# A change to a kernel

A Trainium2 kernel in Tile. Each change is traced through the code before it is run; then its result is given, and at the end why.

## The inputs

From the reference program:

~~~python
D_MODEL = 2048
BATCH = 1
SEQ = 512
DEPTH = 1
HEAD_DIM = 128
A_Q_HEADS = 8
A_KV_HEADS = 2
A_GROUP = A_Q_HEADS // A_KV_HEADS
WINDOW = 128
A_BLOCK = 128
B_HEADS = 8
GRID_W = 64
WIN_H = 8
WIN_W = 16
Q_COL_BLOCK = 16
K_COL_SPAN = Q_COL_BLOCK + WIN_W
D_FF = 5632
CONV_W = 3
ROPE_THETA = 10000.0
EPS = 1e-6
NEG = -1e30
A_Q_DIM = A_Q_HEADS * HEAD_DIM
A_KV_DIM = A_KV_HEADS * HEAD_DIM
B_DIM = B_HEADS * HEAD_DIM
IN_SPLITS = [A_Q_DIM, A_KV_DIM, A_KV_DIM, B_DIM, B_DIM, B_DIM, D_MODEL, D_MODEL]
IN_COLS = sum(IN_SPLITS)
kernel_name = "hybrid_window_gqa_natten_convglu"
_drawn_inputs = setup_inputs
def setup_inputs(seed: int = 0) -> dict:
    key = jax.random.key(seed)
    ks = jax.random.split(key, 20)
    f32 = jnp.float32
    def nrm(k, shape, scale):
        return jax.random.normal(k, shape, f32) * scale
    L = DEPTH
    return {
        "x": jax.random.normal(ks[0], (BATCH, SEQ, D_MODEL), f32),
        "norm_mix": 1.0 + nrm(ks[1], (L, D_MODEL), 0.02),
        "w_in": nrm(ks[2], (L, D_MODEL, IN_COLS), D_MODEL ** -0.5),
        "a_q_norm": 1.0 + nrm(ks[3], (L, HEAD_DIM), 0.02),
        "a_k_norm": 1.0 + nrm(ks[4], (L, HEAD_DIM), 0.02),
        "a_sink": nrm(ks[5], (L, A_Q_HEADS), 0.5),
        "b_q_norm": 1.0 + nrm(ks[6], (L, HEAD_DIM), 0.02),
        "b_k_norm": 1.0 + nrm(ks[7], (L, HEAD_DIM), 0.02),
        "b_rpb": nrm(ks[8], (L, B_HEADS, 2 * WIN_H - 1, 2 * WIN_W - 1), 0.1),
        "w_branch_a": nrm(ks[9], (L, A_Q_DIM, D_MODEL), A_Q_DIM ** -0.5),
        "w_branch_b": nrm(ks[10], (L, B_DIM, D_MODEL), B_DIM ** -0.5),
        "w_out": nrm(ks[11], (L, D_MODEL, D_MODEL), D_MODEL ** -0.5),
        "norm_ffn": 1.0 + nrm(ks[12], (L, D_MODEL), 0.02),
        "w_up": nrm(ks[13], (L, D_MODEL, 2 * D_FF), D_MODEL ** -0.5),
        "conv_w": nrm(ks[14], (L, CONV_W, 2 * D_FF), CONV_W ** -0.5),
        "conv_b": nrm(ks[15], (L, 2 * D_FF), 0.01),
        "w_down": nrm(ks[16], (L, D_FF, D_MODEL), D_FF ** -0.5),
    }
def setup_inputs(seed=0):
    import zlib
    import numpy as np
    out = dict(_drawn_inputs(seed))
    spreads = {}
    factors = {'norm_mix': 8.0,
     'a_q_norm': 8.0,
     'a_k_norm': 8.0,
     'a_sink': 8.0,
     'b_q_norm': 8.0,
     'b_k_norm': 8.0,
     'b_rpb': 6.726,
     'norm_ffn': 3.904,
     'conv_b': 7.769}
    for name, (base, spread) in spreads.items():
        noise = np.random.default_rng([zlib.crc32(name.encode()), seed]).standard_normal(out[name].shape)
        drawn = base * np.exp(spread * noise) if base else spread * noise
        out[name] = __import__('jax').numpy.asarray(drawn.astype(out[name].dtype))
    for name, factor in factors.items():
        out[name] = (out[name] * factor).astype(out[name].dtype)
    return out
~~~

## The kernel

This version passes the check below. Parts that the changes do not touch are left out, as marked.

~~~python
import math
from collections import deque
from contextlib import ExitStack
from functools import partial
import concourse.bass as bass
import concourse.tile as tile
from concourse import mybir
from concourse.masks import make_identity
from concourse._compat import with_exitstack
F32 = mybir.dt.float32
F32R = mybir.dt.float32r
AF = mybir.ActivationFunctionType
ALU = mybir.AluOpType
AX = mybir.AxisListType
PSUM = bass.MemoryType.PSUM
P = 128
D = 2048
S = 512
NT = S // P
KD = D // P
D_FF = 5632
HD = 128
EPS = 1e-6
ISQ = 1.0 / math.sqrt(HD)
KEPT = (("gffn", 16), ("conv_w", 264), ("conv_b", 88))
SMALLS = (("gqb", 1), ("gkb", 1), ("sink", 8), ("gqa", 128), ("gka", 128),
          ("cos", 256), ("sin", 256), ("mask_a", 384))
N_SLOTS, N_EXTRA, N_P, N_TR, N_QR, AHEAD = 56, 8, 8, 4, 7, 400
FILL, EDGE, WARM = 124, 120, 8
FIRST_HEAD, BETWEEN_HEADS, AHEAD_OF_ROWS = 24, 9.5, 5
READY = (2, 4, 6, 9, 12, 15, 16, 16)
LOADS = 1, 2, 3, 5, 6, 7, 8, 9
FORMS = 2, 0, 1, 4, 3, 6, 5
LAST_ORDER = 0, 5, 3, 4, 2, 6, 1
SPLITS_0 = {(0, 0): (3, 4), (0, 1): (5,), (0, 2): (6, 0), (0, 4): (1,), (0, 5): (2,),
            (1, 0): (3,), (1, 1): (4,), (1, 2): (5,), (1, 3): (6,)}
SPLITS = 3, 4, 5, 7, 8, 9, 10, 11
AHEAD_OF_SPLITS = 5, 6, 7, 9, 10, 11, 12
C_QA, C_KVA, C_QB, C_KB, C_VB, C_GA, C_GB = 0, 1024, 1536, 2560, 3584, 4608, 6656
# ... lines 40 to 46 left out
):
    nc = tc.nc
    pool = lambda name, bufs, **kw: ctx.enter_context(tc.tile_pool(name=name, bufs=bufs, **kw))
    const = pool("const", 1)
    small = pool("small", 4)
    fill = pool("fill", 1)
    big = pool("big", 1)
    pool("edge", 1, side="right").tile([P, EDGE], F32, tag="edge", name="edge")
    opened = {name: ExitStack() for name in ("inner", "loads", "rest")}
    def open_(stack, name, **kw):
        return opened[stack].enter_context(
            tc.tile_pool(name=name, bufs=1, reuse_waits="tile", **kw))
    ffn = {"a": pool("wa", 1), "b": open_("inner", "wb"), "q": open_("inner", "q1")}
    tmp = {"p": open_("inner", "tmp1"), "n": 3}
    ffn["f"], ffn["bufs"], ffn["width"] = open_("loads", "f1", side="right"), 4, 7
    ffn["ahead"], ffn["limit"] = 1, -1
    extra = open_("loads", "extra", side="right")
    att = {}
    first_banks = pool("pmm", 4, space=PSUM)
    more_banks = open_("inner", "pmm1", space=PSUM)
    banks = {"mm": deque([first_banks] * 4 + [more_banks] * 4)}
    def slot(dt=F32):
        return big.tile([P, S], dt, tag="s", name="s", bufs=N_SLOTS)
    def sums_slot(j):
        if j >= N_EXTRA // 4:
            return slot(F32R)
        return extra.tile([P, S], F32R, tag="e", name="e", bufs=N_EXTRA)
    def scratch():
        return tmp["p"].tile([P, S], F32, tag="t", name="t", bufs=tmp["n"])
    def bank(tag):
        banks[tag].rotate(-1)
        bufs = 4 if tag == "mm" else N_TR
        return banks[tag][-1].tile([P, S], F32, tag=tag, name=tag, bufs=bufs)
    def dma(dst, src):
        tc.keep_in_program_order(nc.sync.dma_start(dst, src))
    def mm(o, l, r, start, stop):
        return nc.tensor.matmul(
            o, l, r, start=start, stop=stop, skip_group_check=True).ins
    gmix = const.tile([P, KD], F32, tag="gmix", name="gmix")
    tc.keep_in_program_order(nc.scalar.dma_start(gmix, norm_mix))
    warm = const.tile([P, 1], F32, tag="warm", name="warm")
    nc.vector.memset(warm, 0.0)
    ident = const.tile([P, P], F32, tag="ident", name="ident")
    make_identity(nc, ident)
    mhalf = const.tile([P, 16], F32, tag="mhalf", name="mhalf")
    nc.gpsimd.memset(mhalf, -0.5)
    ones = const.tile([P, P], F32, tag="ones", name="ones")
    nc.gpsimd.memset(ones, 1.0)
    idle = bank("mm")
    for _ in range(WARM):
        nc.tensor.matmul(idle[:, :P], ones, ones, start=True, stop=True)
    nsink = const.tile([P, 8], F32, tag="nsink", name="nsink")
    n_kept = sum(width for _, width in KEPT)
    smalls = const.tile([P, n_kept], F32, tag="smalls", name="smalls")
    fill.tile([P, FILL], F32, tag="fill", name="fill")
    part = {}
    def parts_of(held, names):
        at = 0
        for name, width in names:
            part[name] = held[:, at:at + width]
            at += width
    parts_of(smalls, KEPT)
    gffn, cb = part["gffn"], part["conv_b"]
    cw = part["conv_w"].rearrange("p (f w) -> p f w", w=3)
    def load_masks():
        masks = att["rows"].tile([P, 1184], F32, tag="masks", name="masks")
        dma(masks[:, :small_in.shape[1] - n_kept], small_in[:, n_kept:])
        parts_of(masks, SMALLS)
        for name in ("cos", "sin"):
            part[name] = part[name].rearrange("p (t f) -> p t f", t=NT)
        nc.vector.tensor_scalar(nsink, part["sink"], -1.0, None, op0=ALU.mult)
        nc.vector.tensor_scalar(part["gqb"], part["gqb"], ISQ, None, op0=ALU.mult)
        nc.vector.tensor_scalar(part["gqa"], part["gqa"], -1.0, None, op0=ALU.mult)
    steps, units, queue = [], [], deque()
    at = {"load": 0, "sums": 0, "prep": 0, "use": 0}
    keep = tc.keep_in_program_order
    def step(layout, w, cols, acts, evac, k0=0, nk=KD, before=None, pre=None, post=None):
        steps.append(partial(run_step, layout, nk, acts, evac, before, pre, post))
        for k in range(k0, k0 + nk, 2):
            rows = w[k * P:(k + 2) * P]
            units.append(Tiles(
                [rows[:, c:c + n].rearrange("(b p) n -> p b n", p=P) for c, n in cols], len(units)))
    def ready(phase, d):
        while at[phase] < len(units) and at[phase] <= min(at["use"] + d, ffn["limit"]):
            at[phase] += 1
            yield units[at[phase] - 1]
    def load_units(d):
        for u in ready("load", d):
            u.load()
    def prep_to(n, hooks=((), (), ()), **kw):
        for i in range(at["prep"], min(n, ffn["limit"]) + 1):
            load_units(i - at["use"])
            units[i].prep(*hooks, **kw)
            hooks = (), (), ()
            at["prep"] += 1
        run_all(*hooks)
    def run_all(*hooks):
        for works in hooks:
            for work in works:
                work()
# ... lines 147 to 162 left out
    def next_unit():
        u = units[at["use"]]
        at["use"] += 1
        return u
    def run_queued(n):
        with tc.high_priority(offset=AHEAD):
            for _ in range(min(n, len(queue))):
                queue.popleft()()
    timeline, clock = [], {"slot": 0}
    def plan(slot, work, *args):
        timeline.append((slot, len(timeline), partial(work, *args)))
    def run_planned(until):
        timeline.sort()
        with tc.high_priority(offset=AHEAD):
            while timeline and timeline[0][0] <= until:
                timeline.pop(0)[2]()
    def behind_unit():
        return tc.issue_after(last["pe"])
    def run_step(layout, nk, acts, evac, before, pre, post):
        if pre:
            pre()
        kpb, outs = 2, 4
        ps = [bank("mm") for _ in range(outs)]
        def product(u, o, a, k, n=slice(0, S)):
            ah, al = acts[k]
            c = slice(o * P, (o + 1) * P)
            if layout == "f":
                lh, ll, rh, rl = u.hi[:, a, c], u.lo[:, a, c], ah[:, n], al[:, n]
            else:
                lh, ll, rh, rl = ah[:, c], al[:, c], u.hi[:, a, n], u.lo[:, a, n]
            mm(ps[o][:, n], lh, rh, k == n.start == 0, False)
            mm(ps[o][:, n], lh, rl, False, False)
            last["pe"] = mm(ps[o][:, n], ll, rh, False, k == nk - 1)
        for kb in range(nk // kpb):
            if before:
                before(kb)
            u = next_unit()
            advance()
# ... lines 201 to 205 left out
            for o in range(outs):
# ... lines 207 to 209 left out
                for a in range(kpb):
                    product(u, o, a, kb * kpb + a)
                if kb == nk // kpb - 1:
                    with tc.high_priority(offset=2 * AHEAD if timeline else 0):
                        evac(o, ps[o])
        if post:
            post()
    last = {}
    def split(src, alloc=slot, g=None):
        hi, lo = alloc(F32R), alloc(F32R)
        if g is None:
            nc.scalar.copy(hi, src)
            nc.vector.tensor_tensor(lo, src, hi.bitcast(F32), ALU.subtract)
        else:
            last["act"] = nc.scalar.activation(hi, src, AF.Copy, scale=g).ins
            last["dve"] = nc.vector.scalar_tensor_tensor(
                lo, src, g, hi.bitcast(F32), op0=ALU.mult, op1=ALU.subtract).ins
        return hi, lo
    def rs_from(ss, n, count, by, eps):
        nc.vector.tensor_scalar(ss, ss, by / count, eps, op0=ALU.mult, op1=ALU.add)
        nc.gpsimd.tensor_tensor(ss, ss, mhalf[:, :n], ALU.pow)
    def square_sum(name, k, src):
        if k == 0:
            sq = sums[name] = (
                slot() if name == "m" else tmp["p"].tile([P, S], F32, tag="sq", name="sq", bufs=1))
            nc.scalar.activation(sq, src, AF.Square)
        else:
            one = scratch()
            nc.scalar.activation(one, src, AF.Square)
            nc.vector.tensor_tensor(sums[name], sums[name], one, ALU.add)
    def row_factor(name):
        sq, b = sums[name], bank("tr" if "tr" in banks else "mm")
        for t in range(NT):
            with tc.issue_after(last["pe"]):
                nc.tensor.matmul(b[:, t:t + 1], sq[:, t * P:(t + 1) * P], ones[:, :1],
                                 start=True, stop=True)
        rs = const.tile([P, NT], F32, tag="rs" + name, name="rs")
        nc.vector.tensor_scalar(rs, b[:, :NT], 1.0 / D, EPS, op0=ALU.mult, op1=ALU.add)
        if name == "m":
            for by in (1, HD):
                rows["eps", by] = const.tile([P, NT], F32, tag=f"eps{by}", name="eps")
                nc.vector.tensor_scalar(rows["eps", by], rs, by * EPS, None, op0=ALU.mult)
        nc.gpsimd.tensor_tensor(rs, rs, mhalf[:, :NT], ALU.pow)
        def spread():
            diagonal = scratch()
            for t in range(NT):
                d = diagonal[:, t * P:(t + 1) * P]
                nc.vector.tensor_scalar(d, ident, rs[:, t:t + 1], None, op0=ALU.mult)
            with tc.issue_after(last["pe"]):
                nc.tensor.matmul(b, ones, diagonal, start=True, stop=True)
            row = const.tile([P, S], F32, tag="row", name="row")
            nc.scalar.copy(row, b)
            return rs, row
        return spread
    hT, h2T, rows, sums = [], [], {}, {}
    xt, squared, stage_ends = [], [], []
    def load_xT(n):
        for k in range(len(xt), len(xt) + n):
            xt.append(slot() if k < KD - 2 else scratch())
            dma(xt[k], x_t[k * P:(k + 1) * P])
    def first_loads():
        ffn["limit"] = stage_ends[0]
        load_xT(1)
        units[0].load(pieces=2)
        keep(nc.scalar.activation(warm, warm, AF.Square))
        at["load"] = 1
        split_first = lambda: hT.append(split(xt[0], g=gmix[:, :1]))
        prep_to(0, ((split_first,),), pieces=2)
        load_xT(1)
        prep_to(1)
        load_xT(4)
    def split_hT(kb):
        done = len(hT)
        for k in range(done, READY[kb]):
            hT.append(split(xt[k], g=gmix[:, k:k + 1]))
        load_xT(min(READY[min(kb + 3, 7)] , KD) - len(xt))
        if kb == 5:
            dma(smalls, small_in[:, :n_kept])
            ffn["ahead"] = 4
        with tc.issue_after(last["act"]), tc.issue_after(last["dve"]):
            for k in range(len(squared), done):
                squared.append(square_sum("m", k, xt[k]))
    def load_row(src, queue=nc.sync):
        raw = att["rows"].tile([P, 4, HD], F32, tag="qr", name="qr", bufs=N_QR)
        keep(queue.dma_start(raw.rearrange("p h d -> p (h d)"), src))
        return raw
    def head_square(raw, nh, t, sums, by, eps, whole):
        sq = scratch().rearrange("p (h d) -> p h d", d=HD)
        rs = sums[:, t, :nh]
        if whole:
            nc.scalar.activation(sq[:, :nh], raw[:, :nh], AF.Square)
            nc.vector.tensor_reduce(rs, sq[:, :nh], AX.X, ALU.add)
        for h in range(0 if whole else nh):
            nc.scalar.activation(sq[:, h], raw[:, h], AF.Square, accum_out=rs[:, h:h + 1])
        rs_from(rs, nh, HD, by, eps)
    def head_norm(raw, nh, t, sums):
        nc.vector.tensor_tensor(
            raw[:, :nh], raw[:, :nh],
            sums[:, t, :nh].unsqueeze(2).to_broadcast([P, nh, HD]), ALU.mult)
    def rotary(raw, nh, g, t):
        nc.vector.tensor_tensor(
            raw[:, :nh], raw[:, :nh], g.unsqueeze(1).to_broadcast([P, nh, HD]), ALU.mult)
        r4 = raw.rearrange("p h (two f) -> p h two f", two=2)[:, :nh]
        a = scratch().rearrange("p (h two f) -> p h two f", two=2, f=HD // 2)[:, :nh]
        b = scratch().rearrange("p (h two f) -> p h two f", two=2, f=HD // 2)[:, :nh]
        cs = part["cos"][:, t].unsqueeze(1).unsqueeze(1).to_broadcast([P, nh, 2, HD // 2])
        sn = part["sin"][:, t].unsqueeze(1).unsqueeze(1).to_broadcast([P, nh, 2, HD // 2])
        nc.vector.tensor_tensor(a, r4, cs, ALU.mult)
        nc.vector.tensor_tensor(b, r4, sn, ALU.mult)
        nc.vector.tensor_tensor(r4[:, :, 0], a[:, :, 0], b[:, :, 1], ALU.subtract)
        nc.vector.tensor_tensor(r4[:, :, 1], a[:, :, 1], b[:, :, 0], ALU.add)
    def heads_T(tiles, h, g=None, grid=False):
        b = bank("tr")
        bv = b.rearrange("p (c r) -> p r c", r=8)
        for t in range(NT):
            o = bv[:, 2 * t:2 * t + 2] if grid else b[:, t * P:(t + 1) * P]
            with behind_unit():
                nc.tensor.transpose(o, tiles[t][:, h], ident)
        return split(b, g=g)
    class Rows:
        def __init__(self, src, nh, first, every, g=None, on_row=None, scaled=False, queue=nc.sync):
            self.src, self.nh, self.g, self.on_row, self.scaled = src, nh, g, on_row, scaled
            self.queue = queue
            self.tiles, self.loaded = [None] * NT, [None] * NT
            self.sums = small.tile([P, NT, 4], F32, tag="rq", name="rq", bufs=5)
            for t in range(NT):
                plan(first + every * t - AHEAD_OF_ROWS, self.load, t)
                plan(first + every * t, self.work, t)
        def load(self, t):
            self.loaded[t] = load_row(self.src[:, t], self.queue)
        def work(self, t):
            raw, nh = self.loaded[t], self.nh
            if self.on_row:
                self.on_row(t, raw)
            by = HD if self.scaled else 1
            head_square(raw, nh, t, self.sums, by,
                        EPS if self.g is None else rows["eps", by][:, t:t + 1], self.g is None)
            if not self.scaled:
                head_norm(raw, nh, t, self.sums)
            if self.g is not None:
                rotary(raw, nh, part[self.g], t)
            self.tiles[t] = raw
    def split_rows(vh, vl, src, rs):
        nc.scalar.activation(vh, src, AF.Copy, scale=rs)
        nc.vector.scalar_tensor_tensor(
            vl, src, rs, vh.bitcast(F32), op0=ALU.mult, op1=ALU.subtract)
    dram = pool("dram", 1, space=bass.MemoryType.DRAM)
    out_a = [dram.tile([P, S], F32, name=f"out_a{h}") for h in range(8)]
    out_b = [dram.tile([P, S], F32, name=f"out_b{h}") for h in range(8)]
    raw_v = [dram.tile([S, S], F32, name=f"raw_v{i}") for i in range(2)]
    raw_rs = dram.tile([S, 1], F32, name="raw_rs")
    raw_a = [dram.tile([P, NT, S], F32, name=f"raw_a{i}") for i in range(3)]
    raw_b = [dram.tile([P, NT, S], F32, name=f"raw_b{p}") for p in range(4)]
    def project_v(half, **kw):
        by_row = raw_v[half].rearrange("(c r) n -> r c n", r=8)
        def evac(t, ps):
            if t % 2 == 0:
                held["v"] = quad("u")
            o = held["v"][:, t % 2]
            nc.scalar.copy(o, ps)
            for r in range(2):
                nc.gpsimd.dma_start(by_row[2 * t + r], o[64 * r:64 * r + 64])
        step("t", w_in, [(C_VB + half * S, S)], hT, evac, **kw)
    def by_chunks(rows):
        return rows[64:448].rearrange("(i p) n -> p i n", p=P), rows[448:], rows[:64]
    def load_chunks(dst, rows, queue):
        for o, x in zip((dst[:, 1:], dst[:64, 0], dst[64:, 0]), by_chunks(rows)):
            keep(queue.dma_start(o, x))
    def scale_of_chunks():
        rs = rows["rs"]
        for b in range(2):
            nc.gpsimd.dma_start(
                raw_rs.rearrange("(c t b) n -> b c (t n)", t=NT, b=2)[b], rs[64 * b:64 * b + 64])
        rows["rs_v"] = const.tile([P, 4, 1], F32, tag="rs_v", name="rs_v")
        load_chunks(rows["rs_v"], raw_rs, nc.gpsimd)
    def project_b(pair, **kw):
        def evac(t, ps):
            o = scratch()
            nc.scalar.activation(o, ps, AF.Copy, scale=rows["rs"][:, t:t + 1])
            nc.scalar.dma_start(raw_b[pair][:, t], o)
        step("t", w_in, [(C_QB + pair * 256, 256), (C_KB + pair * 256, 256)], hT, evac,
             **kw)
    def heads_b(pair):
# ... lines 393 to 395 left out
        def load_v():
            held_v.append(att["rows"].tile([P, 4, 256], F32, tag="v", name="v", bufs=1))
            c = pair % 2 * 256
            load_chunks(held_v[0], raw_v[pair // 2][:, c:c + 256], nc.gpsimd)
        def head_v(h):
            x = held_v[0][:, :, h * HD:(h + 1) * HD]
            nc.vector.tensor_tensor(
                x, x, rows["rs_v"].to_broadcast([P, 4, HD]), ALU.mult)
            hi, lo = v[h] = slot(F32R), slot(F32R)
            hi, lo = (o.rearrange("p (i d) -> p i d", d=HD) for o in (hi, lo))
            nc.scalar.copy(hi, x)
            nc.vector.tensor_tensor(lo, x, hi.bitcast(F32), ALU.subtract)
        plan(first - 19, load_v)
        def head(dst, i, h, g):
            dst[i] = heads_T(r.tiles, h, part[g], grid=True)
# ... lines 411 to 418 left out
        def row_v(t, raw):
            if t % 2 == 0:
                vh.append(slot(F32R))
                vl.append(slot(F32R))
            half = slice((t % 2) * 256, (t % 2) * 256 + 256)
            split_rows(vh[-1][:, half], vl[-1][:, half],
                       raw[:, 2:].rearrange("p h d -> p (h d)"), rows["rs"][:, t:t + 1])
        def head(r, dst, h):
            dst[h] = heads_T(r.tiles, h)
# ... lines 428 to 437 left out
    BANDS = tuple(
        (max(0, j - 1) * P, (min(4, j + 2) - max(0, j - 1)) * P, 0, S, 0) for j in range(4))
    WINDOWS = (0, 256, 0, 192, 64), (64, 256, 0, S, 0), (192, 256, 0, S, 0), (256, 256, 64, S, 0)
    BAND_CHUNKS = tuple(
        (max(0, i - 1), 1, [i * P - BANDS[j][0] for j in range(max(0, i - 1), min(4, i + 2))])
        for i in range(4))
    WINDOW_CHUNKS = (0, 3, (0, P)), (0, 1, (P, 0)), (1, 1, (P, 0)), (2, 1, (P, 0))
    BAND_GROUPS, WINDOW_GROUPS = ((0, 3), (1,), (2,)), ((0, 1), (2, 3))
    class Head:
        def __init__(self, dst, at, q, k, v_at, add_bias, spans, chunks, groups, sink=None, grid=False):
            self.dst, self.q, self.k, self.v_at, self.add_bias = dst, q, k, v_at, add_bias
            self.spans, self.chunks, self.groups = spans, chunks, groups
            self.sink, self.grid, self.p, self.live, self.b = sink, grid, [], [], {}
            for n in range(2):
                plan(at + 1.5 * n, self.scores, 2 * n)
            at += BETWEEN_HEADS + 0.75
            for n in range(len(groups)):
                plan(at + 2.5 * n, self.turn, n)
                plan(at + 2.5 * n + 4, self.values, n)
        def small(self, name):
            return small.tile([P, 4], F32, tag=name, name=name)
        def scores(self, first):
# ... lines 460 to 462 left out
            for j in (first, first + 1):
# ... lines 464 to 472 left out
                s = att["p"].tile([P, 384], F32, tag="p", name="p", bufs=N_P)
# ... lines 474 to 496 left out
        def turn(self, n):
# ... lines 498 to 505 left out
            ph, pl = (
                att["heads"].tile([P, S], F32R, tag=tag, name=tag, bufs=2) for tag in ("ph", "pl"))
# ... lines 508 to 510 left out
        def values(self, n):
# ... lines 512 to 527 left out
            res = att["heads"].tile([P, S], F32, tag="o", name="o", bufs=2)
# ... lines 529 to 534 left out
    def head_b(h, at, q, k, v, i):
        held_bias = {}
        def load_bias():
            held_bias["b"] = att["heads"].tile([P, 640], F32, tag="bias", name="bias", bufs=2)
            dma(held_bias["b"], bias_b[:, h * 640:(h + 1) * 640])
        def add_bias(j, k0, n, ps, s, least):
            off = (0, 192, 192, 448)[j]
            nc.vector.tensor_tensor_reduce(
                s, ps, held_bias["b"][:, off:off + n], scale=-1.0, scalar=3e38,
                op0=ALU.add, op1=ALU.min, accum_out=least)
# ... lines 545 to 548 left out
    def head_a(h, at, q, k, v, scale, i):
        g = h // 4
        def add_bias(j, k0, n, ps, s, least):
            off = k0 - j * P + P
            nc.vector.tensor_tensor_reduce(
                s, ps, part["mask_a"][:, off:off + n], scale=scale[:, j, i:i + 1],
                scalar=nsink[:, h:h + 1], op0=ALU.add, op1=ALU.min, accum_out=least)
        def v_at(kt):
            c = (kt % 2) * 256 + g * P
            return v[0][kt // 2][:, c:c + P], v[1][kt // 2][:, c:c + P]
        Head(out_a[h], at, lambda: q[i], lambda: k[g], v_at, add_bias,
             BANDS, BAND_CHUNKS, BAND_GROUPS, sink=h)
    early, under_way, windows = deque(), deque(), []
    class Product:
        def __init__(self, w, first, kept, turn):
            self.w, self.first, self.turn = w, first, turn
            self.kept = dram.tile([P, 4, 256], F32, name=f"sums{first}") if kept else None
            self.made = self.ahead = False
        def load(self):
            self.ahead = self.made
            f = self.f = load_tile()
            dma(f[:, 0:2], self.w[:, 1])
            if self.ahead:
                dma(f[:, 2], self.w[:, 0, 0])
                dma(f[:, 3:], self.kept)
            else:
                dma(f[:, 2:4], self.w[:, 0])
        def sums(self):
            if self.ahead:
                return []
            f = self.f
            add = lambda *args: keep(nc.vector.tensor_tensor(*args, ALU.add))
            return [
                lambda: add(f[:, 4:2:-1], f[:, 1:3],
                            f[:, 3].unsqueeze(1).to_broadcast([P, 2, 256])),
                lambda: add(f[:, 6], f[:, 3], f[:, 1]),
                lambda: add(f[:, 5], f[:, 6], f[:, 0])]
        def sums_ahead(self):
            k, (a, b) = self.kept, (self.w[:, i] for i in range(2))
            twice = lambda v: v.unsqueeze(1).to_broadcast([P, 2, 256])
            add = partial(nc.gpsimd.dma_start, accum_op=ALU.add)
            yield nc.gpsimd.dma_start(k[:, 0:2], a)
            yield add(k[:, 0:2], self.w[:, :, 1])
            yield nc.gpsimd.dma_start(k[:, 2:4], twice(k[:, 0]))
            yield add(k[:, 2:4], twice(b[:, 1]))
            yield add(k[:, 2], b[:, 0])
            self.made = True
        def prep_alone(self):
            run_all(carried)
            carried.clear()
            ffn["limit"] -= 1
            self.parts = [None] * 7
            for f in LAST_ORDER:
                src, o = self.f[:, FORMS[f]], slot(F32R)
                keep(nc.scalar.copy(o[:, :256], src))
                keep(nc.vector.tensor_tensor(
                    o[:, 256:], src, o[:, :256].bitcast(F32), ALU.subtract))
                self.parts[f] = o[:, :256], o[:, 256:]
        def prep(self, *hooks):
            forms = []
            for b, (tag, n) in enumerate((("a", 4), ("b", 3))):
                run_all(hooks[b])
                at = 28 if self.turn and b else 16
                hi, lo = (
                    ffn[tag].tile(
# ... lines 614 to 623 left out
    def load_tile():
        return ffn["f"].tile(
            [P, ffn["width"], 256], F32, tag="f", name="f", bufs=ffn["bufs"])
    def make_early():
        u = at["use"]
        for begun, steps_ahead in [*under_way]:
            if (u - begun) % 2:
                continue
            step_ahead = next(steps_ahead, None)
            if step_ahead is None:
                under_way.remove((begun, steps_ahead))
            else:
                keep(step_ahead)
        if early and any(a <= u < b and (u - a) % n == 0 for a, b, n in windows):
            under_way.append((u, early.popleft().sums_ahead()))
    def quad(tag):
        return ffn["q"].tile([P, 2, S], F32, tag=tag, name=tag, bufs=2)
    def form_sums(src):
        y = src.rearrange("p j (t n) -> p (j t) n", t=2)
        one, two = (scratch().rearrange("p (t n) -> p t n", t=2) for _ in range(2))
        t = one[:, 0], one[:, 1], two[:, 0], two[:, 1]
        keep(nc.vector.tensor_tensor(
            one, y[:, 3::-3], y[:, 1].unsqueeze(1).to_broadcast([P, 2, 256]), ALU.subtract))
        keep(nc.vector.tensor_tensor(t[2], t[0], y[:, 0], ALU.add))
        keep(nc.vector.tensor_tensor(t[3], t[2], y[:, 2], ALU.subtract))
        return y, one, two
    def forms(src):
        y, one, two = form_sums(src)
        all_ = y[:, 0], y[:, 2], two[:, 1], one[:, 1], one[:, 0], two[:, 0], y[:, 3]
        res = [slot(F32R) for _ in all_]
        for i in (0, 1, 6, 4, 3, 5, 2):
            v, o = all_[i], res[i]
            nc.scalar.copy(o[:, :256], v)
            nc.vector.tensor_tensor(o[:, 256:], v, o[:, :256].bitcast(F32), ALU.subtract)
        return [(o[:, :256], o[:, 256:]) for o in res]
    def products(w, pairs, acts, evac, before=None, after=None, kept=(), total=None, layout="f", final=None):
        n, ps = len(pairs), []
        def product(u, i, f, ms=range(2)):
            (wh, wl), (ah, al) = u.parts[f], acts[i][f]
            for m in ms:
                o, s = ps[f][:, m * 256:(m + 1) * 256], slice(m * P, (m + 1) * P)
                lh, ll, rh, rl = (
                    (wh[:, s], wl[:, s], ah, al) if layout == "f" else
                    (ah[:, s], al[:, s], wh, wl))
                mm(o, lh, rh, i == m == 0, False)
                mm(o, lh, rl, False, False)
                last["pe"] = mm(o, ll, rh, False, i == n - 1 and m == 1)
# ... lines 671 to 699 left out
    class Tiles:
        at = 0, 32
        def __init__(self, w, first):
            self.w, self.first = w, first
        def load(self, pieces=1):
            self.f = load_tile()[:, :4]
            view, c = self.f.rearrange("p (b c) n -> p b (c n)", b=2), 0
            for w in self.w:
                n = w.shape[-1]
                if pieces == 1:
                    dma(view[:, :, c:c + n], w)
                else:
                    for queue, b, d, e in (
                            (nc.sync, 0, 0, 256), (nc.scalar, 0, 256, 512), (nc.sync, 1, 0, 512)):
                        keep(queue.dma_start(view[:, b, d:e], w[:, b, d:e]))
                c += n
        def sums(self):
            return []
        def prep(self, *hooks, pieces=1):
            hi, lo = (
                ffn["a"].tile(
# ... lines 721 to 735 left out
        at = 16, 16
    def tiles_by_halves(w, pairs, acts, evac, before=None, after=None):
# ... lines 738 to 763 left out
    def combine(ps, evac, total=None):
# ... lines 765 to 768 left out
        add = lambda *args: keep(nc.vector.tensor_tensor(*args))
        four = low[:, :, right] if total is None else v()
        def one():
            keep(nc.scalar.copy(p1, q1))
            add(top[:, :, left], q2, p1, ALU.add)
            keep(nc.scalar.copy(four, q5))
            if total is None:
                keep(nc.scalar.copy(low[:, :, left], q4))
            else:
                a, b = total
                add(low[:, :, left], q4, b[:, :, left], ALU.subtract)
                add(top[:, :, left], top[:, :, left], a[:, :, left], ALU.add)
                add(low[:, :, right], four, b[:, :, right], ALU.subtract)
                add(four, four, a[:, :, right], ALU.add)
        def two():
            add(v2, p1, q6, ALU.subtract)
            add(p1, v2, four, ALU.add)
            add(top[:, :, right], q3, p1, ALU.add)
            if total is not None:
                evac(0, top)
            keep(nc.vector.scalar_tensor_tensor(
                v2, q7, -1.0, v2, op0=ALU.mult, op1=ALU.subtract))
        def three():
            both = low.rearrange("p m (t n) -> p m t n", t=2)
            for m in (slice(0, 2),) if total is None else (slice(0, 1), slice(1, 2)):
                add(both[:, m], v2[:, m].unsqueeze(2).to_broadcast([P, m.stop - m.start, 2, 256]),
                    both[:, m], ALU.subtract)
            evac(top, low) if total is None else evac(1, low)
        return one, two, three
    def combine_last(ps, total, store):
# ... lines 799 to 802 left out
        (tl, tr), (ll, lr), (al, ar), (bl, br) = (
            (t[:, :, left], t[:, :, right]) for t in (top, low, *total))
        op = lambda *args: keep(nc.vector.tensor_tensor(*args))
        keep(nc.scalar.copy(p1, q1))
        op(tl, q1, al, ALU.add)
        op(v2, p1, q6, ALU.subtract)
        op(p1, v2, q5, ALU.add)
        op(lr, q5, br, ALU.subtract)
        op(tr, p1, ar, ALU.add)
        keep(nc.vector.scalar_tensor_tensor(
            v2, q7, -1.0, v2, op0=ALU.mult, op1=ALU.subtract))
        op(lr, v2, lr, ALU.subtract)
        op(ll, q4, bl, ALU.subtract)
        op(ll, v2, ll, ALU.subtract)
        store(1, low, slice(0, 512))
        op(tr, tr, q3, ALU.add)
        store(0, top, right)
        for m in range(2):
            op(tl[:, m], tl[:, m], q2[:, m], ALU.add)
            store(0, top, left, (m,))
    def begin_rows():
        opened["loads"].close()
        ffn["f"], ffn["bufs"], ffn["width"] = open_("rest", "f2", side="right"), 3, 4
        ffn["ahead"], ffn["limit"] = 3, stage_ends[1]
        att["tmp"] = open_("rest", "tmp2", side="right")
        att["rows"] = open_("rest", "rows", side="right")
        load_masks()
        prep_to(at["use"] + 1)
# ... lines 831 to 836 left out
    def begin_attention():
        opened["inner"].close()
        del ffn["q"], ffn["b"]
        tmp["p"], tmp["n"] = att["tmp"], 4
        att["heads"] = open_("rest", "heads", side="right")
        att["p"] = open_("rest", "p", side="right")
        banks["mm"] = deque([first_banks])
        banks["tr"] = deque([open_("rest", "ptr", space=PSUM)])
    def end_attention():
        run_planned(math.inf)
        opened["rest"].close()
        again = lambda name, **kw: ctx.enter_context(
            tc.tile_pool(name=name, bufs=1, reuse_waits="tile", **kw))
        ffn["f"], ffn["bufs"], ffn["width"] = again("f3", side="right"), 4, 7
        ffn["ahead"], ffn["limit"] = 4, len(units) - 1
        ffn["q"] = again("q3", side="right")
        ffn["b"] = again("wb3")
        tmp["p"], tmp["n"] = again("tmp3", side="right"), 3
        del banks["tr"]
        banks["mm"] = deque([first_banks] * 4 + [again("pmm3", space=PSUM)] * 4)
        load_units(2)
    ra, merged, oa, ob, hf, held = {}, [None] * KD, [], [], {}, {}
    gate_a, gate_b = (
        [dram.tile([P, 2, S], F32, name=f"gate_{n}{j}") for j in range(KD // 2)] for n in "ab")
    def before_gates(kb):
        if kb == 1:
            rows["m"] = row_factor("m")
        if kb == 3:
            rows["rs"], rows["m"] = rows["m"]()
            scale_of_chunks()
        form_h(kb)
    def form_h(j):
        a, b = xt[2 * j], xt[2 * j + 1]
        for i, x in enumerate((a, b)):
            keep(nc.scalar.activation(x, x, AF.Copy, scale=gmix[:, 2 * j + i:2 * j + i + 1]))
        left, right = slice(0, 256), slice(256, 512)
        add = lambda *args: keep(nc.vector.tensor_tensor(*args))
        add(b[:, right], b[:, right], a[:, right], ALU.subtract)
        add(a[:, right], a[:, left], a[:, right], ALU.subtract)
        add(a[:, left], a[:, left], b[:, right], ALU.add)
        add(b[:, left], a[:, left], b[:, left], ALU.subtract)
        highs, lows = ((sums_slot(j), sums_slot(j)) for _ in range(2))
        for hi, lo, x in zip(highs, lows, (a, b)):
            keep(nc.scalar.copy(hi, x))
            add(lo, x, hi.bitcast(F32), ALU.subtract)
        half = lambda k, c: (hT[2 * j + k][0][:, c], hT[2 * j + k][1][:, c])
        both = lambda i, c: (highs[i][:, c], lows[i][:, c])
        hf[j] = ([half(0, left), half(1, left), both(1, left), both(0, right),
                   both(1, right), both(0, left), half(1, right)])
    def load_parts(src):
        hi, lo = slot(F32R), slot(F32R)
        dma(lo.bitcast(F32), src)
        return hi, lo
    def split_parts(hi, lo):
        raw = lo.bitcast(F32)
        nc.scalar.copy(hi, raw)
        nc.vector.tensor_tensor(lo, raw, hi.bitcast(F32), ALU.subtract)
    def gate_products(blk, **kw):
        dst, c = (gate_a, gate_b)[blk // 4], C_GA + blk * 512
        def evac(*halves):
            def row_factor_on(u):
                keep(nc.vector.tensor_tensor(
                    u, u, rows["m"].unsqueeze(1).to_broadcast([P, 2, S]), ALU.mult))
            def store():
                for i, u in enumerate(halves):
                    keep(nc.scalar.activation(u, u, AF.Sigmoid))
                    nc.gpsimd.dma_start(dst[2 * (blk % 4) + i], u)
            queue.extend((wait, wait, partial(row_factor_on, halves[0]),
                          partial(row_factor_on, halves[1]), store))
        products(columns(c), range(KD // 2), hf, evac, **kw)
    def columns(c):
        return w_in[:, c:c + 512].rearrange("(d b p) (h n) -> d p b h n", b=2, p=P, h=2)
    def row_products(i, c, **kw):
        def evac(*halves):
            for h, u in enumerate(halves):
                dst = raw_a[i][:, :, h * 256:(h + 1) * 256].rearrange("p (t m) n -> p m t n", m=2)
                src = u.rearrange("p m (t n) -> p m t n", t=2)
                for m in range(2):
                    nc.gpsimd.dma_start(dst[:, m], src[:, m])
        products(columns(c), range(KD // 2), hf, evac, layout="t", **kw)
    def parts_behind(src, dst, first):
        def before(kb):
            n = 2 * (kb - first)
            if 0 <= n < 8:
                dst.extend(load_parts(o) for o in src[n:n + 2])
            for parts in dst[max(0, n - 2):max(0, n)]:
                split_parts(*parts)
        return before
    def branch_a(blk):
        def before(kb):
            if kb == 1:
                for m in range(4 * blk, 4 * blk + 4):
                    ra[m] = slot()
                    nc.gpsimd.dma_start(ra[m], gate_a[m // 2][:, m % 2])
            if blk == 3 and kb == 2:
                end_attention()
            if blk == 3:
                parts_behind(out_b, ob, 0)(kb)
        def evac(o, ps):
            m = 4 * blk + o
            nc.vector.tensor_tensor(ra[m], ps, ra[m], ALU.mult)
        step("f", w_branch_a, [(blk * 512, 512)], oa, evac, nk=8, before=before)
    def branch_b(blk):
        def before(kb):
            if blk == 0:
                parts_behind(out_b, ob, 0)(kb + 4)
            if kb == 1:
                for j in range(2):
                    held[j] = quad("a")
                    nc.gpsimd.dma_start(held[j], gate_b[2 * blk + j])
        def evac(o, ps):
            m = 4 * blk + o
            s, r = held[o // 2][:, o % 2], ra[m]
            nc.vector.tensor_tensor(s, ps, s, ALU.mult)
            nc.vector.tensor_tensor(r, r, s, ALU.add)
            merged[m] = split(r)
        step("f", w_branch_b, [(blk * 512, 512)], ob, evac, nk=8, before=before)
    project_v(0, pre=first_loads, before=split_hT)
    project_v(1, before=before_gates)
# ... lines 956 to 958 left out
        row_products(i, c, after=(
            lambda u: begin_rows() if u == 7 else None) if i == 2 else None)
# ... lines 961 to 972 left out
    total = [dram.tile([P, 2, S], F32, name=f"total{j}") for j in range(KD // 2)]
    def scale_pair(j):
        scaled[j] = quad("a")
        for i in range(2):
            m = 2 * j + i
            nc.scalar.activation(scaled[j][:, i], x2[m], AF.Copy, scale=gffn[:, m:m + 1])
    def form_pair(j):
        if j not in scaled:
            scale_pair(j)
        h2[j] = forms(scaled.pop(j))
    def project_out(n):
        def pre():
            for m in range(4 * n, 4 * n + 4):
                x2[m] = slot()
                dma(x2[m], x_t[m * P:(m + 1) * P])
        def before(kb):
            if n == 1 and kb in (2, 5):
                form_pair(0 if kb == 2 else 1)
            if n == 2 and kb == 3:
                scale_pair(2)
                scale_pair(3)
            if n == 3 and kb in (2, 4, 6):
                form_pair({2: 2, 4: 3, 6: 4}[kb])
        def evac(o, ps):
            m = 4 * n + o
            nc.vector.tensor_tensor(x2[m], ps, x2[m], ALU.add)
            nc.gpsimd.dma_start(total[m // 2][:, m % 2], x2[m])
            square_sum("f", m, x2[m])
# ... lines 1001 to 1004 left out
    act = [dram.tile([P, 8, 256], F32, name=f"act{j}") for j in range(pairs_ff)]
    def scale(u):
        keep(nc.vector.tensor_tensor(
            u, u, rows["f"].unsqueeze(1).to_broadcast([P, 2, S]), ALU.mult))
    class Conv:
        def __init__(self, u, idx):
            self.u, self.idx = u, idx
        def middle(self):
            u, self.o, first = self.u, quad("o"), quad("a")
            for m in range(2):
                i = self.idx + m
                keep(nc.scalar.activation(
                    self.o[:, m], u[:, m], AF.Identity, bias=cb[:, i:i + 1], scale=cw[:, i, 1:2]))
                keep(nc.scalar.activation(first[:, m], u[:, m], AF.Copy, scale=cw[:, i, 0:1]))
            keep(nc.gpsimd.dma_start(
                self.o[:, :, 1:], first[:, :, :S - 1], accum_op=ALU.add))
        def last(self):
            third = quad("a")
            for m in range(2):
                keep(nc.scalar.activation(
                    third[:, m], self.u[:, m], AF.Copy, scale=cw[:, self.idx + m, 2:3]))
            keep(nc.gpsimd.dma_start(
                self.o[:, :, :S - 1], third[:, :, 1:], accum_op=ALU.add))
    parts = [range(7), range(7, 14), range(14, pairs_ff)]
# ... lines 1029 to 1031 left out
    FORM_OF = 0, 7, 1, 6, 4, 3, 5, 2
    VALUES, SUMS = (0, 2), (4, 6)
    def load_act(part, n, blocks=None):
        if 0 <= n < len(parts[part]):
            if n == len(acts[part]):
                acts[part].append(([None] * 8, deque()))
            for b in blocks or (2, 4, 6, 0):
                o = slot(F32R)
                c = slice(0, 512) if b or not part else slice(256, 512)
                dma(o[:, c].bitcast(F32), act[parts[part][n]][:, b:b + (c.stop - c.start) // 256])
                acts[part][n][1].append((b, o, c))
    def split_act(part, n, count=4):
        if 0 <= n < len(parts[part]):
            forms, raws = acts[part][n]
            for _ in range(count):
                b, lo, c = raws.popleft()
                if c.start:
                    hi = lo[:, :256]
                else:
                    hi = slot(F32R)
                keep(nc.scalar.copy(hi, lo[:, c].bitcast(F32)))
                keep(nc.vector.tensor_tensor(
                    lo[:, c], lo[:, c].bitcast(F32), hi.bitcast(F32), ALU.subtract))
                for j in range((c.stop - c.start) // 256):
                    forms[FORM_OF[b + j]] = (
                        hi[:, j * 256:(j + 1) * 256], lo[:, c.start + j * 256:c.start + (j + 1) * 256])
    def up(s):
        def evac(gate, val):
            g, v = Conv(gate, 2 * s), Conv(val, 44 + 2 * s)
            made = []
            def silu():
                keep(nc.scalar.activation(g.o, g.o, AF.Silu))
            def out_part():
                keep(nc.vector.tensor_tensor(v.o, g.o, v.o, ALU.mult))
                made.extend(form_sums(v.o))
                keep(nc.gpsimd.dma_start(act[s][:, :4], made[0]))
            def store():
                for o, x in ((4, made[1]), (6, made[2])):
                    keep(nc.gpsimd.dma_start(act[s][:, o:o + x.shape[1]], x))
            one, two, three = (unfinished.popleft() for _ in range(3))
            queue.extend((
                wait, lambda: (one(), scale(gate)), two,
                lambda: (three(), g.middle(), scale(val)), v.middle, wait, g.last, v.last))
            unfinished.extend((silu, out_part, store))
        def before(i):
            if s == 0 and i in (0, 2, 4):
                form_pair(5 + i // 2)
            if s == 0 and i == 4:
                rows["f"] = row_factor("f")
            if s == 0 and i == 7:
                rows["f"] = rows["f"]()[1]
            if s == pairs_ff - 1:
                load_act(0, i - 1, VALUES)
                split_act(0, i - 5, 2)
        view = w_up.rearrange("(d b p) (h n) -> d p b h n", b=2, p=P, h=2)
        products(view[:, :, :, :, s * 256:(s + 1) * 256], range(KD // 2), h2, evac,
                 before=before,
                 kept={0: range(8), pairs_ff - 1: (2, 4, 5)}.get(s, (2,)))
    def down(n, *run):
        part, pairs, held = run[0], [j for p in run for j in parts[p]], []
        class forms_at:
            def __getitem__(self, i):
                k = len(parts[part])
                return acts[run[i // k]][i % k][0] if len(run) > 1 and i < k else (
                    acts[run[-1]][i - (len(pairs) - len(parts[run[-1]]))][0])
        def before(i):
            if n == part == 0:
                load_act(0, i, SUMS)
            elif len(run) > 1 and i in LOADS:
                load_act(run[1], LOADS.index(i))
            if part == 0 and n == 1 and i == 1:
                queue.extend(unfinished)
            if run[-1] == 2 and i == len(pairs) - 4:
                for j in range(2):
                    held.append(quad("ao"[j]))
                    dma(held[j], total[2 * n + j])
        def after(i):
            if part == 0 and (n, i) in SPLITS_0:
                for j in SPLITS_0[n, i]:
                    split_act(0, j, 2)
            elif len(run) > 1 and i in SPLITS:
                split_act(run[1], SPLITS.index(i))
        def evac(*results):
            for j, r in enumerate(results):
                nc.gpsimd.dma_start(total[2 * n + j], r, accum_op=ALU.add)
        def evac_total(j, r, c=slice(0, 512), ms=range(2)):
            for m in ms:
                queue = (nc.sync, nc.scalar)[m] if n == 3 else nc.gpsimd
                row = (4 * n + 2 * j + m) * P
                queue.dma_start(out[row:row + P, c], r[:, m, c])
        def evac_plain(ps):
            res = quad("u"), quad("u")
            for m in range(4):
                keep(nc.scalar.copy(res[m // 2][:, m % 2], ps[m]))
            evac(*res)
        if part == n == 0:
# ... lines 1128 to 1141 left out
def kernel(**inputs):
# ... lines 1143 to 1156 left out
    def col_mask(j, k0, n):
        qc = 16 * j + np.arange(P)[:, None] // 8
        kc = k0 + np.arange(n)[None, :]
        cs = np.clip(qc - 8, 0, 48)
        return (kc >= cs) & (kc < cs + 16)
# ... lines 1162 to 1190 left out
    args = [nc.dram_tensor(n, v.shape, mybir.dt.from_np(v.dtype), kind="ExternalInput").ap()
            for n, v in arrays.items()]
    args.append(nc.dram_tensor("out_x", (D, S), F32, kind="ExternalOutput").ap())
# ... lines 1194 to 1198 left out
~~~

## The check

Each version is built for the chip and then run in the instruction-level simulator with its race detector on. The run must end, and the outputs must be finite and agree with the reference within bounds. A version can fail by a data race, a semaphore race, a deadlock, NaN or inf, wrong values, a read of memory that it has not written, or a refusal by the build. The simulator fills memory that was never written with NaN and refuses most reads of bytes that still belong to an earlier tile. Tile gives a tile its slot at its first write; tiles of one tag take their slots in the order in which the code first writes them, while other ready work may be reordered; a deadlock over slots is found when the kernel is built.

## Change 1, to the kernel above

~~~diff
--- before.py
+++ after.py
@@ -73,6 +73,8 @@
         return extra.tile([P, S], F32R, tag="e", name="e", bufs=N_EXTRA)
     def scratch():
         return tmp["p"].tile([P, S], F32, tag="t", name="t", bufs=tmp["n"])
+    def scratch_r():
+        return tmp["p"].tile([P, S], F32R, tag="t", name="t", bufs=tmp["n"])
     def bank(tag):
         banks[tag].rotate(-1)
         bufs = 4 if tag == "mm" else N_TR
@@ -238,29 +240,33 @@
             nc.scalar.activation(one, src, AF.Square)
             nc.vector.tensor_tensor(sums[name], sums[name], one, ALU.add)
     def row_factor(name):
-        sq, b = sums[name], bank("tr" if "tr" in banks else "mm")
+        sq, hi, one = sums[name], scratch_r(), scratch_r()[:, :P]
+        nc.scalar.copy(hi, sq)
+        nc.scalar.copy(one, ones)
+        nc.vector.tensor_tensor(sq.bitcast(F32R), sq, hi.bitcast(F32), ALU.subtract)
+        def spread():
+            b = bank("mm")
+            with tc.issue_after(last["pe"]):
+                mm(b, one, hi, True, False)
+                mm(b, one, sq.bitcast(F32R), False, True)
+            row = const.tile([P, S], F32, tag="row", name="row")
+            nc.vector.tensor_scalar(row, b, 1.0 / D, EPS, op0=ALU.mult, op1=ALU.add)
+            nc.gpsimd.tensor_tensor(row, row, mhalf[:, :1].to_broadcast([P, S]), ALU.pow)
+            return row
+        return spread
+    def scale_of_rows(name):
+        b = bank("mm")
         for t in range(NT):
             with tc.issue_after(last["pe"]):
-                nc.tensor.matmul(b[:, t:t + 1], sq[:, t * P:(t + 1) * P], ones[:, :1],
+                nc.tensor.matmul(b[:, t:t + 1], sums[name][:, t * P:(t + 1) * P], ones[:, :1],
                                  start=True, stop=True)
         rs = const.tile([P, NT], F32, tag="rs" + name, name="rs")
         nc.vector.tensor_scalar(rs, b[:, :NT], 1.0 / D, EPS, op0=ALU.mult, op1=ALU.add)
-        if name == "m":
-            for by in (1, HD):
-                rows["eps", by] = const.tile([P, NT], F32, tag=f"eps{by}", name="eps")
-                nc.vector.tensor_scalar(rows["eps", by], rs, by * EPS, None, op0=ALU.mult)
+        for by in (1, HD):
+            rows["eps", by] = const.tile([P, NT], F32, tag=f"eps{by}", name="eps")
+            nc.vector.tensor_scalar(rows["eps", by], rs, by * EPS, None, op0=ALU.mult)
         nc.gpsimd.tensor_tensor(rs, rs, mhalf[:, :NT], ALU.pow)
-        def spread():
-            diagonal = scratch()
-            for t in range(NT):
-                d = diagonal[:, t * P:(t + 1) * P]
-                nc.vector.tensor_scalar(d, ident, rs[:, t:t + 1], None, op0=ALU.mult)
-            with tc.issue_after(last["pe"]):
-                nc.tensor.matmul(b, ones, diagonal, start=True, stop=True)
-            row = const.tile([P, S], F32, tag="row", name="row")
-            nc.scalar.copy(row, b)
-            return rs, row
-        return spread
+        return rs
     hT, h2T, rows, sums = [], [], {}, {}
     xt, squared, stage_ends = [], [], []
     def load_xT(n):
@@ -860,9 +866,11 @@
         [dram.tile([P, 2, S], F32, name=f"gate_{n}{j}") for j in range(KD // 2)] for n in "ab")
     def before_gates(kb):
         if kb == 1:
+            rows["rs"] = scale_of_rows("m")
+        if kb == 2:
             rows["m"] = row_factor("m")
-        if kb == 3:
-            rows["rs"], rows["m"] = rows["m"]()
+        if kb == 4:
+            rows["m"] = rows["m"]()
             scale_of_chunks()
         form_h(kb)
     def form_h(j):
@@ -1079,7 +1087,7 @@
             if s == 0 and i == 4:
                 rows["f"] = row_factor("f")
             if s == 0 and i == 7:
-                rows["f"] = rows["f"]()[1]
+                rows["f"] = rows["f"]()
             if s == pairs_ff - 1:
                 load_act(0, i - 1, VALUES)
                 split_act(0, i - 5, 2)
~~~

### Trace

1. The diff, in order.
 - `scratch_r`: F32R tiles of tag "t" in the `tmp` pool, sharing `scratch()`'s `tmp["n"]` = 3 slots.
 - `row_factor`: takes two such tiles (`hi`, `one`), splits `sq` in place, and returns a `spread` that takes a bank, runs two F32R matmuls, then a DVE scale and a GpSimd pow into `row`.
 - `scale_of_rows`: the old four one-column matmuls, with "rsm" and both `eps` tiles.
 - `before_gates`: calls at kb 1, 2 and 4, instead of 1 and 3.
 - `up`: `rows["f"]()` without `[1]`.

2. Names and return values. `rows["rs"]` becomes a [P,4] tile at kb 1. `scale_of_chunks` reads it at kb 4, and the evacuations in `project_b` come later. `rows["m"]` becomes a closure at kb 2 and the row tile at kb 4; its reader `row_factor_on` belongs to `gate_products`, a later step. `rows["eps", by]` was made only for "m" and still is. For "f", only the second element of the old pair was used, and the new closure returns exactly that. "rsf" had no other printed reader. This closes.

3. Is `sums["m"]` complete at kb 1? `split_hT` squares `range(len(squared), done)`, where `done` is the old length of `hT`. At kb 0 done is 1 (from `first_loads`), at kb 1 it is 2, and at kb 7 it is READY[6] = 16, so all 16 squares are written within `project_v(0)`. `scale_of_rows` reads the F32 sum before `row_factor` overwrites it at kb 2. That write-after-read goes through the same tile and Tile's access tracking orders it.

4. Arithmetic. `hi` = round(sq), `lo` = sq − hi in place, and `one` = 1.0 at [128,128]. The product ones.T @ (hi + lo) is [128,512], each row holding the column sums. It is then multiplied by 1/2048, EPS is added, and pow −0.5 is taken. The old path computed the same factor per row and spread it by a diagonal. The two-part split keeps the residue of the rounding. Values agree closely.

5. Operand legality. The DVE subtract reads SBUF `sq` and `hi` and writes F32R over `sq`, elementwise in place with identical addresses. The DVE reads bank `b` and writes `row` in SBUF, with one PSUM input only. GpSimd reads `row` and `mhalf[:, :1]` broadcast, both SBUF, so the rule in the Trainium skill's "PSUM — Partial Sum Buffer" that GpSimd cannot touch PSUM is kept. `mhalf` column 0 is written by memset. The F32R matmul operands `one` and `hi` are produced by instructions that write F32R. The output is 512 fp32, exactly one bank.

6. Accumulation. The first `mm(b, one, hi, True, False)` covers the whole bank, and the second has start False over the same 512 columns. By the same page the first clears the written bits and sets them, and the second adds. `scale_of_rows` uses start=True on columns 0..3 of another bank; each start clears bits but not data, and nothing accumulates there. This closes.

7. Banks. `idle` takes the first of the eight-entry ring, `project_v(0)` the next four and `project_v(1)` four more. `scale_of_rows` takes the tenth, reusing a bank of `project_v(0)`; `spread` takes the eleventh, also one of those. Those banks are released by `nc.scalar.copy(o, ps)` of the previous step. One extra rotation shifts the ring, which still hands out four and four. For "f" the bank is now taken at i = 7 instead of i = 4; the allocation lines in `products` are left out.

8. Scratch slots for "m". `load_xT` puts `xt[14]` and `xt[15]` in `scratch()`, so two of three "t" slots are held until `form_h(7)`. At kb 2, `hi` takes the third. Where does `one` go? It must wait for `xt[14]`, last read in `form_h(7)` by `add(lo, x, ...)` for the first pair. The old `diagonal` needed only the third slot. This could be a cycle and has to be followed.

9. Who waits on `one`? Its copy is not under `keep`, so it may be scheduled after the kept `form_h(7)` work. Behind it come only the two matmuls into `b`, then `row`, then the gate evacuations. The inputs of `form_h(7)` are `xt[14]`, `xt[15]`, `gmix` and slots of tag "s". The products of `project_v(1)` use `hT`, the units and banks already assigned; the `issue_after(last["pe"])` edge points from an earlier product to the spread, not from the spread to later products. Lines of `run_step` and `advance` are left out, and nothing printed adds the reverse edge.

10. Slots of tag "s", since `sq` is one of the 56. `hT` holds 32, `xt[0..13]` hold 14, and `sq` one: 47. `form_h(0)` and `form_h(1)` use `extra` and free 4, leaving 43. Each of `form_h(2)` to `form_h(6)` takes 4 and frees 2: peaks 47, 49, 51, 53, 55, leaving 53. `form_h(7)` takes 4: 57 with `sq` still held, one over. Formerly `sq` was free after kb 1, giving exactly 56.

11. Does that close the cycle? First writes in `form_h(7)` go hi0, lo0, hi1, lo1. hi0, lo0 and hi1 take slots 54, 55 and 56. lo0 is the last read of `xt[14]`, so its release lets `one` be written, then both matmuls run and `sq` is released, and lo1 takes that slot. The release of `xt[14]` does not need lo1. The chain is tight but acyclic: lo0 → `one` → mm → release of `sq` → lo1. The wait costs time only. It does depend on ACT and PE instructions being reordered past earlier-traced ones, which the unkept copy and matmuls allow.

12. The "f" call. `form_pair(7)` at i = 4 uses two scratches before `row_factor("f")` in the code, and its last readers are the `forms` copies and subtracts; then `hi` and `one` take slots. Those copies and subtracts depend on neither. No printed `scratch()` falls between i = 4 and i = 7, since `up`'s `form_sums` runs from a later queue entry. `sq` for "f" is the single "sq" tile, not a "t" slot. `row` with one buffer is rewritten after the gates' reads of the "m" row, as the tag forces.

13. Removed work. `diagonal` and its readers of `ident` go; `ident` is still used by `transpose`. The old second use of `b` after its read goes as well, leaving no dangling wait. Space does not grow.

14. Weighing. The riskiest new access is `nc.scalar.copy(one, ones)`, blocked on `xt[14]` while `sq` makes a 57th slot demand. The line closing it is `add(lo, x, hi.bitcast(F32), ALU.subtract)` for the first pair, which frees `xt[14]` before the last slot is needed. Left-out ordering lines leave some risk of a slot deadlock at build. The forecast is a pass.

Verdict before the run: it passes the check (chance of passing: 69 in 100).

### Result

The version deadlocked.

~~~text
DeadlockException: Deadlock detected!
Tile t_786 (needed by I-788, InstTensorCopy from kernel.py::245) is waiting for a slot of tag 't' (without tag= or offset=, a tile's tag is its name) of pool 'tmp1' (bufs=3); all of that tag's slots are held by t_394, t_444, t_785.
Tile f_852 (needed by I-853, InstDMACopy from kernel.py::83) is waiting for a slot of tag 'f' (without tag= or offset=, a tile's tag is its name) of pool 'f1' (bufs=4); all of that tag's slots are held by f_641, f_703, f_759, f_808.
If the tiles on a line above must be live at the same time, raise bufs= for their tag or give some of them another tag.
  line 1202, in kernel: with tile.TileContext(nc, schedule_with_timeline_sim=True) as tc:
~~~

## Why change 1 failed

Another version passed the same check. Against the failing version:

~~~diff
--- before.py
+++ after.py
@@ -73,8 +73,6 @@
         return extra.tile([P, S], F32R, tag="e", name="e", bufs=N_EXTRA)
     def scratch():
         return tmp["p"].tile([P, S], F32, tag="t", name="t", bufs=tmp["n"])
-    def scratch_r():
-        return tmp["p"].tile([P, S], F32R, tag="t", name="t", bufs=tmp["n"])
     def bank(tag):
         banks[tag].rotate(-1)
         bufs = 4 if tag == "mm" else N_TR
@@ -92,8 +90,11 @@
     make_identity(nc, ident)
     mhalf = const.tile([P, 16], F32, tag="mhalf", name="mhalf")
     nc.gpsimd.memset(mhalf, -0.5)
-    ones = const.tile([P, P], F32, tag="ones", name="ones")
-    nc.gpsimd.memset(ones, 1.0)
+    ones_r = const.tile([P, P], F32R, tag="ones", name="ones")
+    plain_ones = scratch()[:, :P]
+    nc.gpsimd.memset(plain_ones, 1.0)
+    nc.gpsimd.tensor_copy(ones_r, plain_ones)
+    ones = ones_r.bitcast(F32)
     idle = bank("mm")
     for _ in range(WARM):
         nc.tensor.matmul(idle[:, :P], ones, ones, start=True, stop=True)
@@ -240,15 +241,16 @@
             nc.scalar.activation(one, src, AF.Square)
             nc.vector.tensor_tensor(sums[name], sums[name], one, ALU.add)
     def row_factor(name):
-        sq, hi, one = sums[name], scratch_r(), scratch_r()[:, :P]
+        sq = sums[name]
+        u = ffn["q"].tile([P, 2, S], F32R, tag="u", name="u", bufs=2)
+        hi, lo = u[:, 0], u[:, 1]
         nc.scalar.copy(hi, sq)
-        nc.scalar.copy(one, ones)
-        nc.vector.tensor_tensor(sq.bitcast(F32R), sq, hi.bitcast(F32), ALU.subtract)
+        nc.vector.tensor_tensor(lo, sq, hi.bitcast(F32), ALU.subtract)
         def spread():
             b = bank("mm")
             with tc.issue_after(last["pe"]):
-                mm(b, one, hi, True, False)
-                mm(b, one, sq.bitcast(F32R), False, True)
+                mm(b, ones_r, hi, True, False)
+                mm(b, ones_r, lo, False, True)
             row = const.tile([P, S], F32, tag="row", name="row")
             nc.vector.tensor_scalar(row, b, 1.0 / D, EPS, op0=ALU.mult, op1=ALU.add)
             nc.gpsimd.tensor_tensor(row, row, mhalf[:, :1].to_broadcast([P, S]), ALU.pow)
~~~

The message has `t_786`, needed by InstTensorCopy I-788, waiting for a "t" slot of `tmp1`, which has 3. By the code this is `nc.scalar.copy(one, ones)`. The holders are `t_394`, `t_444` and `t_785`: most likely `xt[14]`, `xt[15]` (`slot() if k < KD - 2 else scratch()`) and `hi`.

`row_factor("m")` runs at kb 2. `xt[14]` and `xt[15]` are last read in `form_h(7)`, at kb 7. `hi` is read only by the subtract and by the matmul in `spread`, which also needs `one`. So `one` can start only after `form_h(7)` has begun.

The second line shows the units between stopped as well: the load I-853 needs `f_852` while four earlier "f" tiles are held. `form_h` and the preps that read these loads are kept in program order on ACT and DVE, so `form_h(7)` likely stands behind them. The message does not print the edge by which the waiting copy holds up the release of an "f" tile; the likely one is a later ACT instruction standing behind it.

The repair takes both tiles out of "t". `ones_r` is made once at the start, its `plain_ones` scratch being needed only early, and `hi` and `lo` go into `u` of tag "u". That cures the demand for a fourth slot. It also frees `sq` once `lo` is formed.

On a chip. The build stops while the instructions are being ordered, so no program exists and nothing reaches a chip.

The trace in hindsight. Steps 9 and 11 went wrong, and step 14 repeats them where it calls `add(lo, x, hi.bitcast(F32), ALU.subtract)` the line that closes the wait. Step 8 had the failing wait exactly: `hi` takes the third "t" slot and `one` waits for `xt[14]`. Step 9 then dismissed it because the copy "is not under `keep`", and step 11 assumed that work traced later could pass it on ACT. Step 9 named the units, but neither step followed their loads between kb 2 and kb 7. The loads go through `ffn["bufs"]` = 4 "f" tiles in kept order, and each further load needs an earlier tile's readers on the engines to finish. A copy stuck for five trips in front of that work should have left the suspicion open.

The count of 57 "s" slots in step 10 recounts correctly, but the message names no "s" tile. The chain in step 11 from lo0 to lo1 was therefore not what stopped the build; that further shortage is not run. The passing version does not have it: `spread` reads `lo` in `u`, so `sq` is released before `form_h(7)` and the peak is 56.

To carry over. When a change takes more tiles of a tag than are free, find the trip at which the present holders are last read. If kept loads and uses through another small ring must pass before that trip, do not clear the wait on the ground that the waiting instruction may be reordered.
